# A change to a kernel

A Trainium2 kernel in raw Bass. Each change is traced through the code before it is run; then its result is given, and at the end why.

## The inputs

From the reference program:

~~~python
D_MODEL = 1024
BATCH = 1
SEQ = 1024
DEPTH = 1
HEAD_DIM = 64
A_GROUPS = ((128, 1), (512, 4), (2048, 16))
A_HEADS = 4
A_QKV_COLS = len(A_GROUPS) * 3 * A_HEADS * HEAD_DIM
A_OUT = A_HEADS * HEAD_DIM
B_Q_HEADS = 8
B_KV_HEADS = 2
B_GROUP = B_Q_HEADS // B_KV_HEADS
B_WINDOW = 128
B_Q_COLS = B_Q_HEADS * HEAD_DIM
B_KV_COLS = B_KV_HEADS * HEAD_DIM
M_HEADS = 4
M_HEAD_DIM = 128
M_Q_COLS = M_HEADS * M_HEAD_DIM
MEM_LEN = 256
IN_SPLITS = (A_QKV_COLS,
             A_QKV_COLS + B_Q_COLS,
             A_QKV_COLS + B_Q_COLS + B_KV_COLS,
             A_QKV_COLS + B_Q_COLS + 2 * B_KV_COLS)
IN_COLS = IN_SPLITS[-1] + M_Q_COLS
N_BRANCH = 3
D_FF = 2816
CONV_WIDTH = 3
ROPE_THETA = 500000.0
ROPE_DIM_FRAC = 4
BLOCK = 128
EPS = 1e-6
kernel_name = 'hybrid_dilated_swa_memory_convffn'
_drawn_inputs = setup_inputs
def setup_inputs(seed: int = 0) -> dict:
    key = jax.random.key(seed)
    ks = jax.random.split(key, 32)
    f32 = jnp.float32
    L = DEPTH
    def w(k, shape, fan_in):
        return jax.random.normal(k, shape, f32) * (fan_in ** -0.5)
    def gain(k, shape):
        return 1.0 + 0.02 * jax.random.normal(k, shape, f32)
    positions = (jax.random.randint(ks[2], (BATCH, 1), 0, 1024, dtype=jnp.int32)
                 + jnp.arange(SEQ, dtype=jnp.int32)[None, :])
    return {
        'x': jax.random.normal(ks[0], (BATCH, SEQ, D_MODEL), f32),
        'mem': jax.random.normal(ks[1], (BATCH, MEM_LEN, D_MODEL), f32),
        'positions': positions,
        'attn_norm': gain(ks[3], (L, D_MODEL)),
        'w_in': w(ks[4], (L, D_MODEL, IN_COLS), D_MODEL),
        'a_q_norm': gain(ks[5], (L, len(A_GROUPS), HEAD_DIM)),
        'a_k_norm': gain(ks[6], (L, len(A_GROUPS), HEAD_DIM)),
        'b_q_norm': gain(ks[7], (L, HEAD_DIM)),
        'b_k_norm': gain(ks[8], (L, HEAD_DIM)),
        'b_sinks': jax.random.normal(ks[9], (L, B_Q_HEADS), f32),
        'mem_norm': gain(ks[10], (L, D_MODEL)),
        'w_mem_kv': w(ks[11], (L, D_MODEL, 2 * M_Q_COLS), D_MODEL),
        'm_q_norm': gain(ks[12], (L, M_HEAD_DIM)),
        'm_k_norm': gain(ks[13], (L, M_HEAD_DIM)),
        'w_o_a': w(ks[14], (L, A_OUT, D_MODEL), A_OUT),
        'w_o_b': w(ks[15], (L, B_Q_COLS, D_MODEL), B_Q_COLS),
        'w_o_m': w(ks[16], (L, M_Q_COLS, D_MODEL), M_Q_COLS),
        'w_gate': w(ks[17], (L, D_MODEL, N_BRANCH * D_MODEL), D_MODEL),
        'b_gate': 0.01 * jax.random.normal(ks[18], (L, N_BRANCH * D_MODEL), f32),
        'w_out': w(ks[19], (L, D_MODEL, D_MODEL), D_MODEL),
        'ffn_norm': gain(ks[20], (L, D_MODEL)),
        'w_up': w(ks[21], (L, D_MODEL, 2 * D_FF), D_MODEL),
        'conv_w': w(ks[22], (L, CONV_WIDTH, 2 * D_FF), CONV_WIDTH),
        'conv_b': 0.01 * jax.random.normal(ks[23], (L, 2 * D_FF), f32),
        'w_down': w(ks[24], (L, D_FF, D_MODEL), D_FF),
    }
def setup_inputs(seed=0):
    import zlib
    import numpy as np
    out = dict(_drawn_inputs(seed))
    spreads = {}
    factors = {'attn_norm': 8.0,
     'a_q_norm': 8.0,
     'a_k_norm': 8.0,
     'b_q_norm': 8.0,
     'b_k_norm': 8.0,
     'b_sinks': 55.203,
     'mem_norm': 8.0,
     'm_q_norm': 8.0,
     'm_k_norm': 8.0,
     'b_gate': 33.767,
     'ffn_norm': 10.677,
     'conv_b': 20.917}
    for name, (base, spread) in spreads.items():
        noise = np.random.default_rng([zlib.crc32(name.encode()), seed]).standard_normal(out[name].shape)
        drawn = base * np.exp(spread * noise) if base else spread * noise
        out[name] = jnp.asarray(drawn.astype(out[name].dtype))
    for name, factor in factors.items():
        out[name] = (out[name] * factor).astype(out[name].dtype)
    return out
~~~

## The kernel

This version passes the check below. Parts that the changes do not touch are left out, as marked.

~~~python
import math
from contextlib import ExitStack
import concourse.bass as bass
import numpy as np
from concourse import mybir
F32 = mybir.dt.float32
F32R = mybir.dt.float32r
I32 = mybir.dt.int32
ALU = mybir.AluOpType
ACT = mybir.ActivationFunctionType
AX = mybir.AxisListType
P = 128
EPS = 1e-6
MASKED = 1e30
START_MIN = 3e38
ROPE_THETA = 500000.0
ROT = 16
HALF = ROT // 2
# ... lines 19 to 27 left out
JOBS = [(s, t) for s, st in enumerate(STAGES) for t in range(st[6])]
KIND = [STAGES[s][0] for s, _ in JOBS]
NJ = len(JOBS)
UNITS_OF = {"memk": 0, "memv": 0, "A": 2, "B": 4, "M": 2}
# ... lines 32 to 38 stand in the diff
    return sum(k in kinds for k in KIND[:max(upto, 0)])
QK_KINDS = ("memk", "A", "B", "M")
V_KINDS = ("memv", "A", "B")
HAS_Q = ("A", "B", "M")
HAS_K = ("memk", "A", "B")
def batches(upto):
# ... lines 45 to 50 stand in the diff
    if kind == "M":
        return True
    return t > 0 if order == 0 else (t % 2 == 1 if order == 1 else False)
# ... lines 54 to 59 stand in the diff
    if order == 1:
        return ap.rearrange("p (b i r) -> p r b i", b=2, r=4)[:, tile // 2, tile % 2, :]
    return ap.rearrange("p (i t) -> p t i", t=8)[:, tile]
def layer(nc, x, mem, positions, attn_norm, w_in, a_q_norm, a_k_norm, b_q_norm, b_k_norm, b_sinks,
          mem_norm, w_mem_kv, m_q_norm, m_k_norm, w_o_a, w_o_b, w_o_m, w_gate, b_gate, w_out,
          ffn_norm, w_up, conv_w, conv_b, w_down, out):
    S, D = x.shape[1], x.shape[2]
    NT, NK = S // P, D // P
    FF = w_down.shape[1]
    x_t = x[0].rearrange("(t p) d -> t p d", p=P)
    mem_t = mem[0].rearrange("(t p) d -> t p d", p=P)
# ... lines 71 to 73 left out
        def sb(name, shape, dt=F32, ctx=whole):
            return ctx.enter_context(nc.sbuf_tensor(name, shape, dt))
        def sem(name):
            return whole.enter_context(nc.semaphore(name))
        ps = whole.enter_context(nc.psum_tensor("ps", [P, 8, 512], F32))
        act_hi = sb("act_hi", [P, NK, S], F32R)
        act_lo = sb("act_lo", [P, NK, S], F32R)
        ident = sb("ident", [P, P])
        ident_ready = sem("ident_ready")
        half_power = sb("half_power", [P, 16])
        attn_out = sb("attn_out", [P, 10, S])
        x1, spare = attn_out[:, 0:NT, :], attn_out[:, NT:NT + 2, :]
# ... lines 86 to 89 left out
            merged = sb("merged", [P, NK, S], ctx=middle)
# ... lines 91 to 93 left out
def input_projections(nc, x_t, mem_t, positions, attn_norm, w_in, a_q_norm, a_k_norm, b_q_norm, b_k_norm,
                      b_sinks, mem_norm, w_mem_kv, m_q_norm, m_k_norm, stats_dram, ps, act_hi, act_lo,
                      ident, ident_ready, half_power, attn_out):
    NK, S = act_hi.shape[1], act_hi.shape[2]
    NX = 10
    inv_d = 1.0 / (NK * P)
    with ExitStack() as ctx:
        def sb(name, shape, dt=F32):
# ... lines 102 to 108 stand in the diff
        v_mem = sb("v_mem", [P, 2, 512])
        masks = sb("masks", [P, 4, P])
        rope_cos = sb("rope_cos", [P, 3, 8, ROT])
        rope_sin = sb("rope_sin", [P, 3, 8, ROT])
        gains = sb("gains", [P, 768])
        norm_gain = sb("norm_gain", [P, 2, NK])
        neg_sink = sb("neg_sink", [P, 8])
        row_sums = sb("row_sums", [P, 16])
# ... lines 117 to 124 left out
        prob = sb("prob", [P, 2, 2, 256])
        prob_t = sb("prob_t", [P, 2, 2, 2, P])
        square = sb("square", [P, 640])
# ... lines 128 to 133 left out
        parity = sb("parity", [P, 2])
        pos_i = sb("pos_i", [P, 3, 8], I32)
        pos_f = sb("pos_f", [P, 3, 8])
        angle = prob[:, 1, :, :].rearrange("p a b -> p (a b)")[:, 0:384].rearrange("p (s n) -> p s n", s=2)
        turns = prob_t[:, 0, :, :, :].rearrange("p e b n -> p (e b n)")[:, 0:384].rearrange("p (s n) -> p s n", s=2)
        merge = {n: sb(f"merge_{n}", [P, w]) for n, w in
                 (("max", 32), ("e", 96), ("total", 32), ("f", 96))}
        x_in = [sem(f"x_in{n}") for n in range(NX)]
# ... lines 142 to 152 stand in the diff
        v_done, turned, q_done, k_done = (sem(n) for n in ("v_done", "turned", "q_done", "k_done"))
# ... lines 154 to 160 stand in the diff
        dve_chain, act_chain, pool_chain = sem("dve_chain"), sem("act_chain"), sem("pool_chain")
        TQ, SC, PT, OB = 4, 5, 6, 7
        def proj_a(j):
            return ps[:, 2 * (j % 2), :]
# ... lines 165 to 192 stand in the diff
            j, u = UNITS[n]
# ... lines 194 to 198 left out
            return small[:, n % 2, e:e + 1], small[:, n % 2, 2 + e:3 + e]
# ... lines 200 to 211 stand in the diff
                sp.wait_ge(exp_done, last_a1)
# ... lines 213 to 218 left out
                for g in range(2):
                    sp.dma_start(stats[:, 1 + g], stats_dram[g].rearrange("(t p) c -> p t c", p=P)).then_inc(stats_in, 16)
            for n in range(8 * len(STAGES)):
                kind, _, _, col, na, nb, _ = STAGES[n // 8]
                src = w_mem_kv if kind in ("memk", "memv") else w_in
# ... lines 224 to 233 stand in the diff
            def link(ins):
                chain[0] += 1
                ins.then_inc(pool_chain, 1)
                pool.wait_ge(pool_chain, chain[0])
# ... lines 238 to 242 left out
            for m, sign, base in ((0, 1, -1), (1, 1, 0), (2, -1, 0), (3, -1, 0)):
                link(pool.affine_select(out=masks[:, m, :], in_=masks[:, m, :], compare_op=ALU.is_ge, fill=MASKED,
                                        base=base, pattern=[[sign, P]], channel_multiplier=-sign))
# ... lines 246 to 264 stand in the diff
                kind, order, g = STAGES[s][:3]
                if kind not in QK_KINDS:
# ... lines 267 to 273 left out
                                   ALU.pow).then_inc(rstd_done, 1)
# ... lines 275 to 281 stand in the diff
                    ins = pool.tensor_tensor(buf[:, h0:h1, :], buf[:, h0:h1, :],
                                             gains[:, off:off + dh].unsqueeze(1).to_broadcast([P, h1 - h0, dh]), ALU.mult)
# ... lines 284 to 295 left out
                link(pool.tensor_tensor(rope_b[:, 0:nh, HALF:ROT], buf[:, :, 0:HALF],
                                        sin[:, :, HALF:ROT].to_broadcast([P, nh, HALF]), ALU.mult))
                pool.tensor_tensor(buf[:, :, 0:ROT], rope_a[:, 0:nh, :], rope_b[:, 0:nh, :],
# ... lines 299 to 307 stand in the diff
                            split_slice(8 * (s + 1) + k)
        @block.scalar
        def _(act):
            with nc.allow_non_contiguous_dma(reason="positions and gains, once"):
                p0 = positions[0]
                act.dma_start(pos_i[:, 0, :], p0.rearrange("(t p) -> p t", p=P)).then_inc(pos_in, 16)
                for b in range(2):
                    act.dma_start(pos_i[:, 1, :].rearrange("p (r b) -> p b r", b=2)[:, b],
                                  p0.rearrange("(b i r) -> b i r", b=2, r=4)[b]).then_inc(pos_in, 16)
                act.dma_start(pos_i[:, 2, :], p0.rearrange("(i t) -> i t", t=8)).then_inc(pos_in, 16)
                for off, src in ((0, a_q_norm[0].rearrange("g d -> (g d)")), (192, a_k_norm[0].rearrange("g d -> (g d)")),
# ... lines 319 to 325 stand in the diff
                act.activation(hi[:, :, c * P:(c + 1) * P], x_slot[n].rearrange("p (k n) -> p k n", n=P),
                               ACT.Copy).then_inc(x_hi, 1)
            chain = [0]
            def link(ins):
# ... lines 330 to 353 stand in the diff
                if kind in QK_KINDS:
                    i = count(QK_KINDS, j)
                    if i >= 1:
                        act.wait_ge(ss_done, i)
# ... lines 358 to 363 stand in the diff
                    ins.then_inc(sq_done, 1)
                    if kind == "B":
# ... lines 366 to 411 left out
            def spread_factors(m, j):
                pair, half, g = merge_batch(m)
                if m == 0:
                    act.wait_ge(factors_ready, 1)
                    act.wait_ge(ss_done, count(QK_KINDS, j))
                else:
                    act.wait_ge(factor_turned, m)
                f = merge["f"][:].rearrange("p (g t h) -> p g t h", g=3, h=4)
# ... lines 420 to 437 stand in the diff
                        cast_slice(8 * (JOBS[j][0] + 1) + k)
                if j == merge_from:
# ... lines 440 to 447 left out
        def _(dve):
            chain = [0]
            def link(ins):
# ... lines 451 to 513 stand in the diff
                    return
                i = count(QK_KINDS, j)
# ... lines 516 to 642 left out
            def merge_use(m):
# ... lines 644 to 652 left out
                if g == 1:
                    src = src.rearrange("p (r b i) -> p b i r", r=4, b=2)[:, half]
                    bank, dst = (a.rearrange("p (i r) -> p i r", r=4) for a in (bank, dst))
                else:
                    src = src.rearrange("p (t i) -> p i t", t=8)[:, half * 64:(half + 1) * 64]
                    bank, dst = (a.rearrange("p (i t) -> p i t", t=8) for a in (bank, dst))
# ... lines 659 to 668 stand in the diff
                        divide(n)
# ... lines 670 to 676 stand in the diff
                for m in merge_at.get(j, ()):
                    merge_use(m)
            copy_out(NU - 2)
            copy_out(NU - 1)
# ... lines 681 to 710 stand in the diff
                    hi, lo = (m[:, k, t * P:(t + 1) * P] for m in (mem_hi, mem_lo))
# ... lines 712 to 724 left out
            def turn(j, batch):
# ... lines 726 to 735 left out
                else:
# ... lines 737 to 743 stand in the diff
                    pe.wait_ge(q_done, q)
                if k:
                    pe.wait_ge(k_done, k)
                used = sum(len(v) for jj, v in merge_at.items() if jj < j + 1)
                if used:
                    pe.wait_ge(factor_used, used)
            def score(n):
                j, u = UNITS[n]
                kind = KIND[j]
# ... lines 753 to 778 stand in the diff
                if KIND[j] == "A":
                    pe.wait_ge(exp_done, n + 1)
# ... lines 781 to 788 left out
            def weigh_values(n):
# ... lines 790 to 797 left out
                for e in range(2):
                    for b in range(first, 2):
# ... lines 800 to 803 left out
                        else:
                            c = 64 * (2 * u + e if kind == "A" else e)
                            v = v_ring[:, (j - 1 + b) % RK, c:c + 64]
                            dst = ps[64 * e:64 * e + 64, OB, 0:P]
                        ins = pe.matmul(dst, v, prob_t[:, n % 2, e, b, :], start=(b == first), stop=(b == 1))
# ... lines 809 to 814 stand in the diff
                    pe.wait_ge(factor_used, m)
                pe.wait_ge(spread_done, m + 1)
# ... lines 817 to 820 left out
            for j in range(NJ + LAG + 1):
                for k in range(8):
                    if j < NJ:
                        project(j, k)
                    if k in step_slices(j):
# ... lines 826 to 828 left out
# ... lines 829 to 835 stand in the diff
                for m in merge_at.get(j, ()):
# ... lines 837 to 840 left out
def gated_outputs(nc, w_gate, b_gate, w_o_a, w_o_b, w_o_m, ps, act_hi, act_lo, attn_out, merged):
    NK = act_hi.shape[1]
# ... lines 843 to 847 left out
        def sb(name, shape, dt=F32):
            return ctx.enter_context(nc.sbuf_tensor(name, shape, dt))
        def sem(name):
            return ctx.enter_context(nc.semaphore(name))
# ... lines 852 to 974 left out
def output_projection(nc, x_t, w_out, ffn_norm, ps, act_hi, act_lo, ident, half_power, merged, x1):
    NT, NK, D = x1.shape[1], act_hi.shape[1], x1.shape[2]
    NRAW_O = 3
    with ExitStack() as ctx:
        def sb(name, shape, dt=F32):
            return ctx.enter_context(nc.sbuf_tensor(name, shape, dt))
        def sem(name):
            return ctx.enter_context(nc.semaphore(name))
# ... lines 983 to 985 left out
        gain = sb("ffn_gain", [P, NK])
        sums = sb("x1_sums", [P, NT])
        rstd = sb("x1_rstd", [P, NT])
        wo_in = [sem(f"wo_in{n}") for n in range(NRAW_O)]
        res_in = [sem(f"res_in{t}") for t in range(NT)]
        gain_in, wo_hi_done, wo_lo_done, m_hi, m_lo = (sem(n) for n in ("gain_in", "wo_hi_done", "wo_lo_done", "m_hi", "m_lo"))
        out_done, x1_done, x1_sq, x1_ms, x1_rs, x1_scaled, x1_turned, x1_gained, h_hi, h_lo = (
            sem(n) for n in ("out_done", "x1_done", "x1_sq", "x1_ms", "x1_rs", "x1_scaled", "x1_turned", "x1_gained", "h_hi", "h_lo"))
# ... lines 994 to 998 left out
        def _(sp):
            for n in range(NS):
                half, k = n // NK, n % NK
                if n >= NRAW_O:
                    sp.wait_ge(wo_lo_done, n - NRAW_O + 1)
                sp.dma_start(wo_raw[:, n % NRAW_O, :], w_out[0, k * P:(k + 1) * P, half * 512:(half + 1) * 512]
                             ).then_inc(wo_in[n % NRAW_O], 16)
                if half:
                    sp.dma_start(x1[:, k, :], x_t[k]).then_inc(res_in[k], 16)
            with nc.allow_non_contiguous_dma(reason="one gain per partition"):
                sp.dma_start(gain[:, :], ffn_norm[0].rearrange("(k p) -> p k", p=P)).then_inc(gain_in, 16)
        @block.scalar
        def _(act):
            for n in range(NS):
                if n < NK:
                    act.activation(act_hi[:, n, :], merged[:, n, :], ACT.Copy).then_inc(m_hi, 1)
# ... lines 1015 to 1020 left out
            for t in range(NT):
# ... lines 1022 to 1024 left out
                act.activation(merged[:, t, :], x1[:, t, :], ACT.Square, accum_out=sums[:, t:t + 1]).then_inc(x1_sq, 1)
                if t >= 1:
                    high(t - 1)
            high(NT - 1)
        @block.gpsimd
        def _(pool):
            for n in range(NS):
                if n < NK:
                    pool.wait_ge(m_hi, n + 1)
                    pool.tensor_tensor(act_lo[:, n, :], merged[:, n, :], act_hi[:, n, :].bitcast(F32), ALU.subtract).then_inc(m_lo, 1)
                pool.wait_ge(wo_hi_done, n + 1)
                pool.tensor_tensor(wo_lo[:, n // NK, n % NK, :], wo_raw[:, n % NRAW_O, :],
                                   wo_hi[:, n // NK, n % NK, :].bitcast(F32), ALU.subtract).then_inc(wo_lo_done, 1)
            def low(t):
# ... lines 1039 to 1050 left out
        def _(dve):
            def gained(t):
                dve.wait_ge(x1_turned, t + 1)
                dve.tensor_tensor(merged[:, t, :].rearrange("p (k n) -> p k n", n=P),
                                  turned(t).rearrange("p (k n) -> p k n", n=P),
                                  gain[:].unsqueeze(2).to_broadcast([P, NK, P]), ALU.mult).then_inc(x1_gained, 1)
            dve.wait_ge(gain_in, 16)
            for t in range(NT):
                dve.wait_ge(res_in[t], 16)
                for half in range(2):
                    n = 2 * t + half
                    dve.wait_ge(out_done, n + 1)
                    dst = x1[:, t, half * 512:(half + 1) * 512]
                    dve.tensor_tensor(dst, ps[:, n % 4, :], dst, ALU.add).then_inc(x1_done, 1)
# ... lines 1065 to 1096 left out
    NK, S, NT = act_hi.shape[1], act_hi.shape[2], x1.shape[1]
# ... lines 1098 to 1102 left out
        def sb(name, shape, dt=F32):
            return ctx.enter_context(nc.sbuf_tensor(name, shape, dt))
        def sem(name):
            return ctx.enter_context(nc.semaphore(name))
# ... lines 1107 to 1352 left out
    for i, (shape, dtype) in enumerate(_OUTS):
# ... lines 1354 to 1358 left out
~~~

## The check

Each version is built for the chip and then run in the instruction-level simulator with its race detector on. The run must end, and the outputs must be finite and agree with the reference within bounds. A version can fail by a data race, a semaphore race, a deadlock, NaN or inf, wrong values, a read of memory that it has not written, or a refusal by the build. The simulator fills memory that was never written with NaN and refuses most reads of bytes that still belong to an earlier tile.

## Change 1, to the kernel above

~~~diff
--- before.py
+++ after.py
@@ -32,7 +32,6 @@
 UNITS = [(j, u) for j in range(NJ) for u in range(UNITS_OF[KIND[j]])]
 NU = len(UNITS)
 LAG = 2
-NRAW = 2
 RQ, RK = 3, 4
 BATCHES = {"memk": 1, "memv": 0, "A": 1, "B": 2, "M": 1}
 def count(kinds, upto):
@@ -45,6 +44,18 @@
     return sum(BATCHES[k] for k in KIND[:max(upto, 0)])
 def units_before(j):
     return sum(UNITS_OF[k] for k in KIND[:max(j, 0)])
+def raw_slot(n):
+    if n < 24:
+        first, places = 0, (0, 1, 2, 3)
+    elif n < 48:
+        first, places = 24, (0, 1, 8, 9, 10, 11)
+    else:
+        first, places = 48, (0, 1, 4, 5, 6, 7)
+    return places[(n - first) % len(places)]
+def raw_before(n):
+    return next((m for m in range(n - 1, -1, -1) if raw_slot(m) == raw_slot(n)), None)
+def raw_uses(n):
+    return sum(raw_slot(m) == raw_slot(n) for m in range(n + 1))
 def has_prev(j):
     s, t = JOBS[j]
     kind, order = STAGES[s][:2]
@@ -54,6 +65,11 @@
 def step_slices(j):
     n = UNITS_OF[KIND[j - LAG]] if 0 <= j - LAG < NJ else 0
     return {0: [], 2: [1, 4], 4: [0, 2, 4, 6]}[n]
+def slot_of(n):
+    j, u = UNITS[n]
+    return j + LAG, step_slices(j + LAG)[u]
+def units_scored(slot, k):
+    return sum(slot_of(n) <= (slot, k) for n in range(NU))
 def token_tile(ap, order, tile):
     if order == 0:
         return ap[:, tile * P:(tile + 1) * P]
@@ -102,7 +118,7 @@
             return ctx.enter_context(nc.sbuf_tensor(name, shape, dt))
         def sem(name):
             return ctx.enter_context(nc.semaphore(name))
-        w_raw = sb("w_raw", [P, NRAW, 768])
+        w_raw = sb("w_raw", [P, 2, 768])
         w_hi = sb("w_hi", [P, NK, 768], F32R)
         w_lo = sb("w_lo", [P, NK, 768], F32R)
         k_mem = sb("k_mem", [P, 4, 256])
@@ -142,11 +158,12 @@
         const_in = sem("const_in")
         pos_in = sem("pos_in")
         masks_built = sem("masks_built")
-        x_sq, x_rstd, x_scaled, x_turned, x_gained, x_hi, x_lo = (
-            sem(n) for n in ("x_sq", "x_rstd", "x_scaled", "x_turned", "x_gained", "x_hi", "x_lo"))
+        gain_in, gain_turned, gain_ready = sem("gain_in"), sem("gain_turned"), sem("gain_ready")
+        x_sq, x_rstd, x_scaled, x_turned, x_gained, x_hi, x_lo_even, x_lo_odd = (
+            sem(n) for n in ("x_sq", "x_rstd", "x_scaled", "x_turned", "x_gained", "x_hi", "x_lo_even", "x_lo_odd"))
         angles_ready, sines_ready, rope_ready = sem("angles_ready"), sem("sines_ready"), sem("rope_ready")
         sink_ready = sem("sink_ready")
-        raw_in = [sem(f"raw_in{n}") for n in range(NRAW)]
+        raw_in = [sem(f"raw_in{n}") for n in range(12)]
         w_hi_done, w_lo_done, w_used = sem("w_hi_done"), sem("w_lo_done"), sem("w_used")
         proj_done, sq_done, ss_done, rstd_done, normed, roped = (
             sem(n) for n in ("proj_done", "sq_done", "ss_done", "rstd_done", "normed", "roped"))
@@ -154,7 +171,7 @@
         scored, min_done, exp_done, prob_done, prob_turned, prob_copied, pv_done, o_done, sink_gap, sink_exp = (
             sem(n) for n in ("scored", "min_done", "exp_done", "prob_done", "prob_turned", "prob_copied",
                              "pv_done", "o_done", "sink_gap", "sink_exp"))
-        spread_done, first_scored = sem("spread_done"), sem("first_scored")
+        spread_done = sem("spread_done")
         stats_out, stats_in, shift_ready, shift_exp, factors_ready, factor_turned, factor_used = (
             sem(n) for n in ("stats_out", "stats_in", "shift_ready", "shift_exp", "factors_ready",
                              "factor_turned", "factor_used"))
@@ -165,28 +182,36 @@
         def proj_b(j):
             return ps[:, 2 * (j % 2) + 1, 0:256]
         def wide(n):
-            return ps[:, 2 * (n % 2):2 * (n % 2) + 2, :].rearrange("p b n -> p (b n)")
-        scores = ps[:, SC, :].rearrange("p (e n) -> p e n", e=2)
+            return ps[:, 4 + 2 * (n % 2):6 + 2 * (n % 2), :].rearrange("p b n -> p (b n)")
+        scores = ps[:, TQ:SC + 1, 0:256]
         prob_turn = ps[:, PT, :].rearrange("p (e b n) -> p e b n", e=2, b=2)
         last_job_of = {s: max(j for j in range(NJ) if JOBS[j][0] == s) for s in range(len(STAGES))}
-        merge_from = next(j for j in range(NJ) if KIND[j] == "B") + 4
+        merge_from = next(j for j in range(NJ) if KIND[j] == "B") + 2
         merge_at = {merge_from + 1 + i // 3: [3 * (i // 3) + n for n in range(3)] for i in range(12)}
         def merge_batch(m):
             return m // 6, (m // 3) % 2, m % 3
         x_slot = [attn_out[:, n, :] for n in range(NX)]
-        def x_low(pool, n):
-            pool.wait_ge(x_hi, n + 1)
+        gain_rows = square[0:2 * NK, 0:P]
+        squares_junk = square[:, :].bitcast(mybir.dt.bfloat16)[:, 0:NK * P]
+        def raw(n):
+            return w_raw[:, raw_slot(n), :] if raw_slot(n) < 2 else attn_out[:, raw_slot(n) - 2, :]
+        def x_split(eng, n):
+            eng.wait_ge(x_lo_even, (n + 1) // 2)
+            eng.wait_ge(x_lo_odd, n // 2)
+        def pair_of(slot):
+            return (2 * slot + 2, 2 * slot + 3) if 0 <= slot < 4 else ()
+        def x_low(eng, n):
+            eng.wait_ge(x_hi, n + 1)
             hi, lo, c = (mem_hi, mem_lo, n) if n < 2 else (act_hi, act_lo, n - 2)
-            pool.tensor_tensor(lo[:, :, c * P:(c + 1) * P], x_slot[n].rearrange("p (k n) -> p k n", n=P),
-                               hi[:, :, c * P:(c + 1) * P].bitcast(F32), ALU.subtract).then_inc(x_lo, 1)
+            eng.tensor_tensor(lo[:, :, c * P:(c + 1) * P], x_slot[n].rearrange("p (k n) -> p k n", n=P),
+                              hi[:, :, c * P:(c + 1) * P].bitcast(F32), ALU.subtract
+                              ).then_inc(x_lo_odd if n % 2 else x_lo_even, 1)
         def v_wait(eng, j):
             before = units_before(j - RK + 2)
             if before:
                 eng.wait_ge(pv_done, before)
         def count_b(n):
             return sum(KIND[j] == "B" for j, _ in UNITS[:n])
-        def count_ab(n):
-            return sum(KIND[j] != "M" for j, _ in UNITS[:n])
         def count_bm(n):
             return sum(KIND[j] != "A" for j, _ in UNITS[:n])
         def unit_stats(n, e):
@@ -200,12 +225,10 @@
         block = ctx.enter_context(nc.Block())
         @block.sync
         def _(sp):
-            for n in range(NX):
-                sp.dma_start(x_slot[n], mem_t[n] if n < 2 else x_t[n - 2]).then_inc(x_in[n], 16)
-                if n == 1:
-                    with nc.allow_non_contiguous_dma(reason="one gain per partition"):
-                        sp.dma_start(norm_gain[:, 0, :], attn_norm[0].rearrange("(k p) -> p k", p=P)).then_inc(const_in, 16)
-                        sp.dma_start(norm_gain[:, 1, :], mem_norm[0].rearrange("(k p) -> p k", p=P)).then_inc(const_in, 16)
+            for n in range(2):
+                sp.dma_start(x_slot[n], mem_t[n]).then_inc(x_in[n], 16)
+            sp.dma_start(gain_rows[0:NK, :], attn_norm[0].rearrange("(k p) -> k p", p=P)).then_inc(gain_in, 16)
+            sp.dma_start(gain_rows[NK:2 * NK, :], mem_norm[0].rearrange("(k p) -> k p", p=P)).then_inc(gain_in, 16)
             def reorder_stats():
                 last_a1 = units_before(last_job_of[3] + 1)
                 last_a2 = units_before(last_job_of[4] + 1)
@@ -224,10 +247,19 @@
                 k = n % 8
                 if n == 8 * 6:
                     reorder_stats()
-                if n >= NRAW:
-                    sp.wait_ge(w_lo_done, n - NRAW + 1)
-                sp.dma_start(w_raw[:, n % NRAW, 0:na + nb],
-                             src[0, k * P:(k + 1) * P, col:col + na + nb]).then_inc(raw_in[n % NRAW], 16)
+                if raw_before(n) is not None:
+                    sp.wait_ge(w_lo_done, raw_before(n) + 1)
+                if n // 8 == 0 and raw_slot(n) >= 2:
+                    x_split(sp, 2)
+                if n in (2, 4, 6, 8):
+                    for m in (n, n + 1):
+                        sp.dma_start(x_slot[m], x_t[m - 2]).then_inc(x_in[m], 16)
+                if n == 24 + 2:
+                    x_split(sp, NX)
+                if n == 48 + 2:
+                    sp.wait_ge(factor_used, 12)
+                sp.dma_start(raw(n)[:, 0:na + nb],
+                             src[0, k * P:(k + 1) * P, col:col + na + nb]).then_inc(raw_in[raw_slot(n)], 16)
         @block.gpsimd
         def _(pool):
             chain = [0]
@@ -246,19 +278,18 @@
             link(pool.memset(prob[:, 1, 1, 0:64], 0.0))
             pool.affine_select(out=prob[:, 1, 1, 0:64], in_=prob[:, 1, 1, 0:64], compare_op=ALU.not_equal, fill=MASKED,
                                base=0, pattern=[[-2, 64]], channel_multiplier=1).then_inc(masks_built, 1)
-            for n in range(NX):
+            def x_rms(n):
                 pool.wait_ge(x_sq, n + 1)
                 link(pool.tensor_scalar(row_rstd[:, n:n + 1], row_sums[:, n:n + 1], inv_d, EPS, ALU.mult, ALU.add))
                 pool.tensor_tensor(row_rstd[:, n:n + 1], row_rstd[:, n:n + 1], half_power[:, 0:1],
                                    ALU.pow).then_inc(x_rstd, 1)
-                if n >= 2:
-                    x_low(pool, n - 2)
-            x_low(pool, NX - 2)
-            x_low(pool, NX - 1)
+            for n in (0, 1):
+                x_rms(n)
+            x_low(pool, 0)
             def split_slice(n):
                 kind, _, _, col, na, nb, _ = STAGES[n // 8]
                 pool.wait_ge(w_hi_done, n + 1)
-                pool.tensor_tensor(w_lo[:, n % 8, 0:na + nb], w_raw[:, n % NRAW, 0:na + nb],
+                pool.tensor_tensor(w_lo[:, n % 8, 0:na + nb], raw(n)[:, 0:na + nb],
                                    w_hi[:, n % 8, 0:na + nb].bitcast(F32), ALU.subtract).then_inc(w_lo_done, 1)
             def norm_and_rope(j):
                 s, t = JOBS[j]
@@ -275,7 +306,7 @@
                 buf = qk[:, i % 2, 0:nh * dh].rearrange("p (h d) -> p h d", d=dh)
                 pool.wait_ge(normed, i + 1)
                 if i == 0:
-                    pool.wait_ge(const_in, 16 * 9)
+                    pool.wait_ge(const_in, 16 * 7)
                 parts = {"memk": ((0, 4, 640),), "A": ((0, 4, 64 * g), (4, 8, 192 + 64 * g)),
                          "B": ((0, 8, 384), (8, 10, 448)), "M": ((0, 4, 512),)}[kind]
                 for h0, h1, off in parts:
@@ -299,9 +330,15 @@
                                    ALU.add).then_inc(roped, 1)
             for k in range(8):
                 split_slice(k)
+            for n in pair_of(0):
+                x_rms(n)
             for j in range(NJ + LAG + 1):
+                for n in pair_of(j + 1):
+                    x_rms(n)
                 if 0 <= j - 1 < NJ:
                     norm_and_rope(j - 1)
+                for n in pair_of(j)[:1]:
+                    x_low(pool, n)
                 for s in last_job_of:
                     if last_job_of[s] == j and s + 1 < len(STAGES):
                         for k in range(8):
@@ -319,7 +356,6 @@
                                  (384, b_q_norm[0]), (448, b_k_norm[0]), (512, m_q_norm[0]), (640, m_k_norm[0])):
                     act.dma_start(gains[:, off:off + src.shape[0]], src.partition_broadcast(P)).then_inc(const_in, 16)
                 act.dma_start(neg_sink[:, :], b_sinks[0].partition_broadcast(P)).then_inc(const_in, 16)
-            junk = ps[:, PT:OB + 1, :].rearrange("p b n -> p (b n)")
             def x_high(n):
                 act.wait_ge(x_gained, n + 1)
                 hi, c = (mem_hi, n) if n < 2 else (act_hi, n - 2)
@@ -330,24 +366,23 @@
                 chain[0] += 1
                 ins.then_inc(act_chain, 1)
                 act.wait_ge(act_chain, chain[0])
-            for n in range(NX):
+            def x_square(n):
                 act.wait_ge(x_in[n], 16)
                 if n >= 1:
                     act.wait_ge(x_sq, n)
-                act.activation(junk, x_slot[n], ACT.Square, accum_out=row_sums[:, n:n + 1]).then_inc(x_sq, 1)
-                if n >= 2:
-                    x_high(n - 2)
-            x_high(NX - 2)
-            x_high(NX - 1)
-            act.wait_ge(angles_ready, 1)
-            sines = angle
-            act.activation(turns[:, :, :], sines, ACT.Sin).then_inc(sines_ready, 1)
+                before = count(QK_KINDS, (n - 2) // 2 - 1)
+                if before:
+                    act.wait_ge(ss_done, before)
+                act.activation(squares_junk, x_slot[n], ACT.Square, accum_out=row_sums[:, n:n + 1]).then_inc(x_sq, 1)
+            def sines():
+                act.wait_ge(angles_ready, 1)
+                act.activation(turns[:, :, :], angle[:, :, :], ACT.Sin).then_inc(sines_ready, 1)
             def cast_slice(n):
                 _, _, _, col, na, nb, _ = STAGES[n // 8]
-                act.wait_ge(raw_in[n % NRAW], 16 * (n // NRAW + 1))
+                act.wait_ge(raw_in[raw_slot(n)], 16 * raw_uses(n))
                 if n >= 8:
                     act.wait_ge(w_used, n - 7)
-                act.activation(w_hi[:, n % 8, 0:na + nb], w_raw[:, n % NRAW, 0:na + nb], ACT.Copy).then_inc(w_hi_done, 1)
+                act.activation(w_hi[:, n % 8, 0:na + nb], raw(n)[:, 0:na + nb], ACT.Copy).then_inc(w_hi_done, 1)
             def squares(j):
                 kind = KIND[j]
                 act.wait_ge(proj_done, j + 1)
@@ -358,6 +393,8 @@
                     spreads = sum(len(v) for jj, v in merge_at.items() if jj <= j)
                     if spreads:
                         act.wait_ge(factor_turned, spreads)
+                    if j < 4:
+                        act.wait_ge(x_sq, min(2 * j + 6, NX))
                     ins = act.activation(square[:, 0:512], proj_a(j), ACT.Square)
                     if kind == "B":
                         ins = act.activation(square[:, 512:640], proj_b(j)[:, 0:128], ACT.Square)
@@ -420,18 +457,33 @@
                 act.activation(square[:, 0:512].rearrange("p (t e d) -> p t e d", t=4, e=2),
                                f[:, g, 4 * half:4 * half + 4, 2 * pair:2 * pair + 2].unsqueeze(3).to_broadcast([P, 4, 2, 64]),
                                ACT.Copy).then_inc(spread_done, 1)
+            act.wait_ge(gain_turned, 1)
+            act.activation(norm_gain[:].rearrange("p a k -> p (a k)"), ps[:, OB, 0:2 * NK], ACT.Copy).then_inc(gain_ready, 1)
+            for n in (0, 1):
+                x_square(n)
+            for n in (0, 1):
+                x_high(n)
             for k in range(8):
                 cast_slice(k)
+            for n in pair_of(0):
+                x_square(n)
             n = 0
             for j in range(NJ + LAG + 1):
                 if 0 <= j - 1 < NJ:
                     squares(j - 1)
+                for m in pair_of(j + 1):
+                    x_square(m)
+                if j == 4:
+                    sines()
                 for k in range(8):
                     if k in step_slices(j):
                         exps(n)
                         if n >= 1:
                             copy_probs(n - 1)
                         n += 1
+                    if k == 4:
+                        for m in pair_of(j):
+                            x_high(m)
                     if k == 5 and 0 <= j - 1 < NJ:
                         copy_q(j - 1)
                     if j in last_job_of.values() and JOBS[j][0] + 1 < len(STAGES):
@@ -451,63 +503,61 @@
                 chain[0] += 1
                 ins.then_inc(dve_chain, 1)
                 dve.wait_ge(dve_chain, chain[0])
-            dve.wait_ge(const_in, 16 * 9)
             def x_scale(n):
                 dve.wait_ge(x_rstd, n + 1)
                 dve.tensor_scalar(x_slot[n], x_slot[n], row_rstd[:, n:n + 1], None, ALU.mult).then_inc(x_scaled, 1)
             def x_gain(n):
                 dve.wait_ge(x_turned, n + 1)
+                if n == 0:
+                    dve.wait_ge(gain_ready, 1)
                 g = norm_gain[:, 1 if n < 2 else 0, :].unsqueeze(2).to_broadcast([P, NK, P])
                 dve.tensor_tensor(x_slot[n].rearrange("p (k n) -> p k n", n=P),
                                   wide(n).rearrange("p (k n) -> p k n", n=P), g, ALU.mult).then_inc(x_gained, 1)
-            for n in range(NX):
-                x_scale(n)
-                if n >= 1:
-                    x_gain(n - 1)
-            x_gain(NX - 1)
-            link(dve.tensor_scalar(neg_sink[:, :], neg_sink[:, :], -1.0, None, ALU.mult))
-            dve.wait_ge(masks_built, 1)
-            link(dve.tensor_reduce(parity[:, 1:2], prob[:, 1, 1, 0:64], AX.X, ALU.add))
-            link(dve.tensor_scalar(parity[:, 0:1], parity[:, 1:2], -1.0, MASKED, ALU.mult, ALU.add))
-            own = masks[:, 3, :].rearrange("p (i h) -> p h i", h=2)
-            for h in range(2):
-                ins = dve.tensor_scalar(own[:, h, :], own[:, h, :], parity[:, h:h + 1], None, ALU.max)
-                if h == 0:
-                    link(ins)
-            link(ins)
-            dve.wait_ge(pos_in, 16 * 4)
-            link(dve.tensor_copy(pos_f[:], pos_i[:]))
-            freqs = np.exp(np.arange(HALF, dtype=np.float32) * np.float32(-2.0 * math.log(ROPE_THETA) / ROT))
-            cosine = angle[:, 0, :].rearrange("p (o f) -> p o f", f=HALF)
-            sine = angle[:, 1, :].rearrange("p (o f) -> p o f", f=HALF)
-            for f in range(HALF):
-                for part in (cosine, sine):
-                    ins = dve.tensor_scalar(part[:, :, f], pos_f[:].rearrange("p o t -> p (o t)"), float(freqs[f]), None, ALU.mult)
-                    link(ins)
-            magic = 1.5 * 2.0 ** 23
-            two_pi = 2.0 * math.pi
-            part1 = 6.28125
-            part2 = 507.0 / 262144.0
-            part3 = two_pi - part1 - part2
-            link(dve.tensor_scalar(turns[:, 0, :], angle[:, 0, :], 1.0 / two_pi, 0.25, ALU.mult, ALU.add))
-            link(dve.tensor_scalar(turns[:, 0, :], turns[:, 0, :], magic, None, ALU.add))
-            link(dve.tensor_scalar(turns[:, 1, :], angle[:, 1, :], 1.0 / two_pi, magic, ALU.mult, ALU.add))
-            link(dve.tensor_scalar(turns[:, :, :], turns[:, :, :], -magic, None, ALU.add))
-            for part in (part1, part2, part3):
-                link(dve.scalar_tensor_tensor(out=angle[:, :, :], in0=turns[:, :, :], scalar=-part, in1=angle[:, :, :],
-                                              op0=ALU.mult, op1=ALU.add))
-            link(dve.tensor_scalar(angle[:, 0, :], angle[:, 0, :], math.pi / 2, None, ALU.add))
-            dve.tensor_scalar(angle[:, :, :], angle[:, :, :], 3.1415925, -3.1415925, ALU.min, ALU.max).then_inc(angles_ready, 1)
-            dve.wait_ge(sines_ready, 1)
-            cos_v = turns[:, 0, :].rearrange("p (o f) -> p o f", f=HALF)
-            sin_v = turns[:, 1, :].rearrange("p (o f) -> p o f", f=HALF)
-            rc = rope_cos[:].rearrange("p o t f -> p (o t) f")
-            rs = rope_sin[:].rearrange("p o t f -> p (o t) f")
-            link(dve.tensor_copy(rc[:, :, 0:HALF], cos_v))
-            link(dve.tensor_copy(rc[:, :, HALF:ROT], cos_v))
-            link(dve.tensor_scalar(rs[:, :, 0:HALF], sin_v, -1.0, None, ALU.mult))
-            dve.tensor_copy(rs[:, :, HALF:ROT], sin_v).then_inc(rope_ready, 1)
-            dve.wait_ge(rope_ready, 1)
+            def tables():
+                dve.wait_ge(const_in, 16 * 7)
+                link(dve.tensor_scalar(neg_sink[:, :], neg_sink[:, :], -1.0, None, ALU.mult))
+                dve.wait_ge(masks_built, 1)
+                link(dve.tensor_reduce(parity[:, 1:2], prob[:, 1, 1, 0:64], AX.X, ALU.add))
+                link(dve.tensor_scalar(parity[:, 0:1], parity[:, 1:2], -1.0, MASKED, ALU.mult, ALU.add))
+                own = masks[:, 3, :].rearrange("p (i h) -> p h i", h=2)
+                for h in range(2):
+                    ins = dve.tensor_scalar(own[:, h, :], own[:, h, :], parity[:, h:h + 1], None, ALU.max)
+                    if h == 0:
+                        link(ins)
+                link(ins)
+                dve.wait_ge(pos_in, 16 * 4)
+                link(dve.tensor_copy(pos_f[:], pos_i[:]))
+                freqs = np.exp(np.arange(HALF, dtype=np.float32) * np.float32(-2.0 * math.log(ROPE_THETA) / ROT))
+                cosine = angle[:, 0, :].rearrange("p (o f) -> p o f", f=HALF)
+                sine = angle[:, 1, :].rearrange("p (o f) -> p o f", f=HALF)
+                for f in range(HALF):
+                    for part in (cosine, sine):
+                        ins = dve.tensor_scalar(part[:, :, f], pos_f[:].rearrange("p o t -> p (o t)"), float(freqs[f]), None, ALU.mult)
+                        link(ins)
+                magic = 1.5 * 2.0 ** 23
+                two_pi = 2.0 * math.pi
+                part1 = 6.28125
+                part2 = 507.0 / 262144.0
+                part3 = two_pi - part1 - part2
+                link(dve.tensor_scalar(turns[:, 0, :], angle[:, 0, :], 1.0 / two_pi, 0.25, ALU.mult, ALU.add))
+                link(dve.tensor_scalar(turns[:, 0, :], turns[:, 0, :], magic, None, ALU.add))
+                link(dve.tensor_scalar(turns[:, 1, :], angle[:, 1, :], 1.0 / two_pi, magic, ALU.mult, ALU.add))
+                link(dve.tensor_scalar(turns[:, :, :], turns[:, :, :], -magic, None, ALU.add))
+                for part in (part1, part2, part3):
+                    link(dve.scalar_tensor_tensor(out=angle[:, :, :], in0=turns[:, :, :], scalar=-part, in1=angle[:, :, :],
+                                                  op0=ALU.mult, op1=ALU.add))
+                link(dve.tensor_scalar(angle[:, 0, :], angle[:, 0, :], math.pi / 2, None, ALU.add))
+                dve.tensor_scalar(angle[:, :, :], angle[:, :, :], 3.1415925, -3.1415925, ALU.min, ALU.max).then_inc(angles_ready, 1)
+                dve.wait_ge(sines_ready, 1)
+                cos_v = turns[:, 0, :].rearrange("p (o f) -> p o f", f=HALF)
+                sin_v = turns[:, 1, :].rearrange("p (o f) -> p o f", f=HALF)
+                rc = rope_cos[:].rearrange("p o t f -> p (o t) f")
+                rs = rope_sin[:].rearrange("p o t f -> p (o t) f")
+                link(dve.tensor_copy(rc[:, :, 0:HALF], cos_v))
+                link(dve.tensor_copy(rc[:, :, HALF:ROT], cos_v))
+                link(dve.tensor_scalar(rs[:, :, 0:HALF], sin_v, -1.0, None, ALU.mult))
+                dve.tensor_copy(rs[:, :, HALF:ROT], sin_v).then_inc(rope_ready, 1)
+                dve.wait_ge(rope_ready, 1)
             def normalise(j):
                 kind = KIND[j]
                 if kind not in QK_KINDS:
@@ -659,10 +709,25 @@
                 dve.tensor_tensor(src, bank, src, ALU.mult).then_inc(factor_used, 1)
                 dve.wait_ge(factor_used, m + 1)
                 link(dve.tensor_tensor(dst, dst, src, ALU.add))
+            for n in (0, 1):
+                x_scale(n)
+            for n in (0, 1):
+                x_gain(n)
+            x_low(dve, 1)
+            for n in pair_of(0):
+                x_scale(n)
             n = 0
             for j in range(NJ + LAG + 1):
                 if 0 <= j - 1 < NJ:
                     normalise(j - 1)
+                for m in pair_of(j + 1):
+                    x_scale(m)
+                for m in pair_of(j):
+                    x_gain(m)
+                for m in pair_of(j)[1:]:
+                    x_low(dve, m)
+                if j == 4:
+                    tables()
                 for k in range(8):
                     if k in step_slices(j):
                         minima(n)
@@ -670,7 +735,7 @@
                         if n >= 2:
                             copy_out(n - 2)
                         n += 1
-                    if k == 7 and 0 <= j - 1 < NJ:
+                    if 0 <= j - 1 < NJ and k == (7 if KIND[j - 1] == "B" else 5):
                         copy_k(j - 1)
                 if j == merge_from:
                     merge_factors()
@@ -681,30 +746,37 @@
         @block.tensor
         def _(pe):
             pe.wait_ge(ident_ready, 1)
-            for n in range(NX):
+            pe.wait_ge(gain_in, 32)
+            pe.transpose(ps[:, OB, 0:2 * NK], gain_rows, ident[0:2 * NK, 0:2 * NK]).then_inc(gain_turned, 1)
+            def turn_x(n):
                 pe.wait_ge(x_scaled, n + 1)
                 if n >= 2:
                     pe.wait_ge(x_gained, n - 1)
+                    keys = count(HAS_K, (n - 2) // 2 - 1)
+                    if keys:
+                        pe.wait_ge(k_done, keys)
+                elif n == 1:
+                    pe.wait_ge(gain_ready, 1)
                 for k in range(NK):
                     ins = pe.transpose(wide(n)[:, k * P:(k + 1) * P], x_slot[n][:, k * P:(k + 1) * P], ident[:])
                 ins.then_inc(x_turned, 1)
+            for n in (0, 1):
+                turn_x(n)
             def project(j, k):
                 s, t = JOBS[j]
                 kind, order, _, _, na, nb, tiles = STAGES[s]
                 n = 8 * s + k
                 if k == 0:
                     if kind in ("memk", "memv"):
-                        pe.wait_ge(x_lo, 2)
+                        x_split(pe, 2)
                     elif s == 2:
-                        pe.wait_ge(x_lo, 3 + t)
+                        x_split(pe, 3 + t)
                     if j >= 2:
                         if count(QK_KINDS, j - 1):
                             pe.wait_ge(sq_done, count(QK_KINDS, j - 1))
                             pe.wait_ge(normed, count(QK_KINDS, j - 1))
                         if count(V_KINDS, j - 1):
                             pe.wait_ge(v_done, count(V_KINDS, j - 1))
-                    else:
-                        pe.wait_ge(x_gained, NX)
                 if t == 0:
                     pe.wait_ge(w_lo_done, n + 1)
                 if kind in ("memk", "memv"):
@@ -737,7 +809,11 @@
                     for b in range(4):
                         ins = pe.transpose(bank[:, b, :], buf[:, b * P:(b + 1) * P], ident[:])
                 ins.then_inc(turned, 1)
+            def scores_read(n):
+                if n >= 1:
+                    pe.wait_ge(exp_done if KIND[UNITS[n - 1][0]] == "M" else min_done, n)
             def bank_free(j, batch):
+                scores_read(units_scored(j + 1, 5 if batch == 0 else 7))
                 q = count(HAS_Q, j + (1 if batch else 0))
                 k = count(HAS_K, j)
                 if q:
@@ -753,26 +829,24 @@
                 if kind != "M" or u == 0:
                     pe.wait_ge(q_done, count(HAS_Q, j) + 1)
                     pe.wait_ge(k_done, count(HAS_K, j) + (kind != "M"))
-                if n >= 1:
-                    if KIND[UNITS[n - 1][0]] == "M":
-                        pe.wait_ge(exp_done, n)
-                    else:
-                        pe.wait_ge(min_done, n)
+                scores_read(n)
+                slot, k = slot_of(n)
+                pe.wait_ge(q_done, count(HAS_Q, slot if k > 5 else slot - 1))
+                pe.wait_ge(k_done, count(HAS_K, slot - 1))
+                used = sum(len(v) for jj, v in merge_at.items() if jj < slot)
+                if used:
+                    pe.wait_ge(factor_used, used)
                 for e in range(2):
                     if kind == "M":
                         h = 2 * u + e
                         ins = pe.matmul(scores[:, e, :], q_ring[:, j % RQ, h, :], k_mem[:, h, :], start=True, stop=True)
                         continue
-                    if e == 1:
-                        pe.wait_ge(first_scored, count_ab(n) + 1)
                     rows = slice(64 * e, 64 * e + 64)
                     q = q_ring[rows, j % RQ, u, :]
                     kk = u if kind == "A" else 0
                     if has_prev(j):
                         pe.matmul(scores[:, e, 0:P], q, k_ring[rows, (j - 1) % RK, kk, :], start=True, stop=True)
                     ins = pe.matmul(scores[:, e, P:256], q, k_ring[rows, j % RK, kk, :], start=True, stop=True)
-                    if e == 0:
-                        ins.then_inc(first_scored, 1)
                 ins.then_inc(scored, 1)
             def turn_probs(n):
                 j = UNITS[n][0]
@@ -809,6 +883,7 @@
                 ins.then_inc(pv_done, 1)
             def turn_factors(m, j):
                 pair, half, g = merge_batch(m)
+                scores_read(units_scored(j, 7))
                 pe.wait_ge(q_done, count(HAS_Q, j))
                 pe.wait_ge(k_done, count(HAS_K, j))
                 if m:
@@ -829,7 +904,11 @@
                         if n >= 2:
                             weigh_values(n - 2)
                         n += 1
+                    if k in (3, 4) and pair_of(j):
+                        turn_x(pair_of(j)[k - 3])
                     if k == 5 and 0 <= j - 1 < NJ:
+                        if j <= 4:
+                            pe.wait_ge(x_gained, min(2 * j + 3, NX))
                         turn(j - 1, 0)
                     if k == 7 and 0 <= j - 1 < NJ:
                         turn(j - 1, 1)
~~~

### Trace

1. The diff, in order.
- `raw_slot`, `raw_before`, `raw_uses` replace `NRAW`: 12 raw places, two in `w_raw`, ten in `attn_out`.
- `slot_of`, `units_scored`: schedule helpers.
- Semaphores: `gain_in`, `gain_turned`, `gain_ready`, `x_lo_even`, `x_lo_odd`; `first_scored` and `x_lo` go.
- `wide(n)` moves to banks 4-7; `scores` becomes banks 4 and 5, 256 columns each; `merge_from` moves from B+4 to B+2.
- `gain_rows` and bf16 `squares_junk` lie in `square`.
- SP: gains as rows, x tiles between weight slices, raw slices into `attn_out`.
- Pool, ACT, DVE, PE: x tiles 2-9 are handled in job slots 0-3; `tables()` and `sines()` at slot 4; `copy_k` at k=5 except for B.
- PE: new waits in `bank_free`, `score`, `turn_factors`.

2. Gains. DMAs fill `square[0:16,0:128]`; PE waits `gain_in` 32, both DMAs at 16, and transposes [16,128] to [128,16] with `ident[0:16,0:16]` in bank 7. Rows 0-7 are attn and 8-15 mem, matching `norm_gain[:, 0/1]`. ACT waits `gain_turned`, copies, and only then writes junk to `square`. PE writes bank 7 again in `turn_x(1)`, after `gain_ready`. DVE waits `gain_ready` at n=0. `const_in` now has six gains plus the sink, 7 DMAs, matching 16*7.

3. Is `square` shared safely? Junk is 1024 bf16 = 2048 of 2560 bytes. `x_square(6)` runs in slot 1 with before = count(QK, 1) = 1: it waits `ss_done` 1, so the sum of job 0 has read. `x_square(8)` waits 2. `squares(0)` waits `x_sq` 6, and 0..5 are issued by slot 0; `squares(1)` waits 8; 6 and 7 were issued in slot 1. `squares(4)` has no such wait, but ACT already passed `x_gained` 10 in `x_high(9)`, which follows `x_rstd` 10 and `x_sq` 10. The accumulator output `row_sums` stays fp32, and a bf16 SBUF output is legal for ScalarE.

4. Raw places. Slices 0-3 take 0,1,2,3; slice 2 lands in `attn_out[:,0]`, which is x slot 0. `x_split(sp, 2)` waits even 1, odd 1: tiles 0 and 1 have had their last reader. Slice 4 waits `w_lo_done` 1. Slices 18, 19, 22, 23 use attn 0,1; A's outputs come after job 4, which needs `w_lo_done` 24. Slice 26 goes to attn 6 after `x_split(sp, 10)`, even 5, odd 5. Slice 24 has `raw_before` 20, slice 48 has 42, slice 54 has 48. Slices 50-53 go to attn 2-5 after `factor_used` 12, when all merge sources have been read. The lines that place B's and M's outputs are left out. `raw_uses` gives the cumulative count on each semaphore, and each reuse waits for the earlier slice to be consumed, so two DMAs never share one count in flight, the hazard the Trainium skill's "DMA: Bandwidth & Descriptors" describes.

5. Do x tiles deadlock in slots 0-3? Slot 1: ACT `squares(0)`, then `x_square(6,7)` waits `ss_done` 1 from DVE `normalise(0)`. Pool's `x_rms(6,7)` precedes `norm_and_rope(0)`; `ss_done` comes from DVE before it needs `rstd_done`. The square of job 0 does not depend on Pool's later work, so the chain is DVE sum, ACT square, Pool x, Pool rstd, DVE normalise.
PE turns tiles 4, 5 at k=3,4; `x_scaled` came in slot 0. ACT's casts 8-11 before `x_high` need `w_used` 1-4, which PE gives at k=0..3. Slice 12 waits `w_lo_done` 9, and Pool reaches it after `x_low(4)`, needing only `x_hi` 5. That closes. x loads for 8, 9 sit at slice 8, needing `w_lo_done` 5, granted before the loop.

6. Bank sharing by `wide`. Tile 4 overwrites banks 4,5 after `x_gained` 3 (tile 2 read). `turn(0,0)` waits `x_gained` 5, so tile 4 is read; tile 6 waits `k_done` 1, so `copy_k(0)` has read the turn bank. Slot 3: tile 8 waits `k_done` 2. Slot 4 waits `x_gained` 10, before any score or prob turn. Projections keep banks 0-3, so dropping the `x_gained` NX wait leaves nothing open.

7. `x_lo` users. PE at job 4 waits `x_split(3)`: even 2, odd 1, tiles 0,1,2. Job 11 waits 10: even 5, odd 5. Pool alone increments even and DVE alone odd, so no increment can substitute for another.

8. Scores. `first_scored` kept two row tiles from writing one bank at the same time; now e=0 writes bank 4 and e=1 bank 5, so different row tiles use different banks, which meets the rule in "PSUM — Partial Sum Buffer" in the Trainium skill that they not access one bank at the same time. Bank 4 is also TQ. `turn(j,0)` runs in slot j+1 at k=5 and waits for units up to (j+1,5). Unit 0 is at (6,1): `count(HAS_Q, 5)` = 1 and `count(HAS_K, 5)` = 3, available after slot 5. Middle, slot 31 with B: the k=6 unit waits q of job 30, copied by ACT at k=5; k only through job 29, since `turn(30,1)` comes at k=7. For the last M unit, slot 45, counts saturate. `scores_read` takes `exp_done` for M; ACT's `exps` at k=4 precedes `copy_q` at k=5. No cycle.

9. Could `copy_k` at k=5 lose an ordering? For A and memk slots, DVE has unit work at 0,2,4,6 only when job slot-2 is B, and then slot-1 is B or M. Nothing lies between k=5 and k=7, so the queue is the same.

10. Tables at slot 4. They write `prob[:,1]` and `prob_t[:,0]`; the first unit is in slot 6. DVE waits `sines_ready` and `rope_ready` before `normalise(4)`, so the first rope use and the first `minima` follow. ACT reaches `sines()` after `squares(3)`, which is memv, without needing DVE's later work.

11. Merge at B+2 = slot 30. Last A units are in slot 29; their `copy_out` happens at units 2 later, slot 30 k=0 and k=2, before `merge_factors()`. SP reaches slice 48 after slice 47, whose `raw_before` 41 needs `w_lo_done` 42 in slot 27; the stats then wait on A's exps in slot 29. Merges run in slots 31-34 and M's casts in slot 35, so `factor_used` 12 is reachable. `turn_factors` waits `scores_read(units_scored(j, 7))`, and a later score waits `factor_used` 3, 6, 9, 12. Does `spread_factors(3)` overwrite `square` before job 31's sum? ACT's `exps` in slot 32 follow minima issued after `normalise(31)`, which orders it.

12. No fault stands in the printed lines. The riskiest new access is the score in bank 4, shared with the turn bank; `scores_read` in `bank_free` and the `q_done`, `k_done` waits in `score` close it. Remaining doubt lies in the left-out readers of `scores` and placement of B and M outputs. The forecast is a pass.

Verdict before the run: it passes the check (chance of passing: 77 in 100).

### Result

The version failed with a data race.

~~~text
RaceCondition: Single-core race (core 0)
WRITE(attn_out) without proper synchronization with prior op READ(attn_out) which is DVE instruction #634, but this WRITE is only synchronized with DVE instructions through #633. The current op is SDMA packets on HWDGE queue of SP (qSPDynamicHW) engines 0,1,2,3,4,5,6,7,8,9,10,11,12,13,14,15 (#70 on engine 0).
Prior Instruction I-3521 : DVE TensorTensor wait:S[factor_used]>=12 out=[dt.float32@attn_out_set+1536:[[10240, 128], [1, 512]]] in=[dt.float32@attn_out_set+1536:[[10240, 128], [1, 512]], dt.float32@attn_out_set+5184:[[10240, 128], [1, 64], [128, 8]]] op=AluOpType.add  update:S[dve_chain]++1
Current Instruction I-178 :  SP DMACopy out=[dt.float32@attn_out_set+5120:[[10240, 128], [1, 512]]] in=[dt.float32@in_w_in_dram_set+2296832:[[3584, 128], [1, 512]]] queue=qSPDynamicHW mode=Copy oob_is_err=True cce_op=AluOpType.bypass single_packet=False ant_dge_precooked=True  update:S[raw_in7]+=16
~~~

## Trying a fix

The message sets a write of `attn_out` at element 5120, 512 wide, by SP against DVE #634, an add that reads from element 5184. With rows of 1024, both lie in `attn_out[:, 5]`. The write increments `raw_in7`, so it is slice 53, whose raw place is 7. The add is the last merge's (m = 11): `factor_used` 12 is incremented by the multiply before it, and the add signals only `dve_chain`. The new `sp.wait_ge(factor_used, 12)` therefore covers DVE through #633 only, and step 5 of the trace does not hold in 4; it is step 4 that takes the multiply for the last reader. SP needs the completion of add 11. Earlier adds are already awaited through `link`. The other printed `factor_used` waits are PE's and protect the bank, which the multiply reads last.

~~~diff
--- before.py
+++ after.py
@@ -172,5 +172,5 @@
             sem(n) for n in ("scored", "min_done", "exp_done", "prob_done", "prob_turned", "prob_copied",
                              "pv_done", "o_done", "sink_gap", "sink_exp"))
-        spread_done = sem("spread_done")
+        spread_done, merge_added = sem("spread_done"), sem("merge_added")
         stats_out, stats_in, shift_ready, shift_exp, factors_ready, factor_turned, factor_used = (
             sem(n) for n in ("stats_out", "stats_in", "shift_ready", "shift_exp", "factors_ready",
@@ -258,5 +258,5 @@
                     x_split(sp, NX)
                 if n == 48 + 2:
-                    sp.wait_ge(factor_used, 12)
+                    sp.wait_ge(merge_added, 1)
                 sp.dma_start(raw(n)[:, 0:na + nb],
                              src[0, k * P:(k + 1) * P, col:col + na + nb]).then_inc(raw_in[raw_slot(n)], 16)
@@ -709,5 +709,10 @@
                 dve.tensor_tensor(src, bank, src, ALU.mult).then_inc(factor_used, 1)
                 dve.wait_ge(factor_used, m + 1)
-                link(dve.tensor_tensor(dst, dst, src, ALU.add))
+                ins = dve.tensor_tensor(dst, dst, src, ALU.add)
+                if m == 11:
+                    ins.then_inc(merge_added, 1)
+                    dve.wait_ge(merge_added, 1)
+                else:
+                    link(ins)
             for n in (0, 1):
                 x_scale(n)
~~~

The last add now raises `merge_added`, and SP waits for it before slices 50 to 53. DVE issues that add only after its waits on the earlier ones, so one count covers all merges. DVE keeps its own wait, and `chain[0]` still matches `dve_chain`. The add runs in slot 34, before the casts of slot 35, so no cycle arises. One semaphore is added. The remaining risk is a later fault in the placement of the B or M outputs, which is likely sound. Chance of passing: 87 in 100.

The patched version stopped with an error in the simulator.

~~~text
RuntimeError: Attempt to wait on semaphore #175 tap0_done1 but uncleared and last updated by pool_chain
~~~

### A second try, on top of the first

The run shows no race at `attn_out` now; the first fault is gone, and one that it may have hidden shows. The message says that `tap0_done1` has number 175, which `pool_chain` used before it and which is uncleared. Recounted, `input_projections` takes 75 semaphores after `ident_ready`, so the version before the change took 61: ten more for `raw_in`, three for the gains, one for `x_lo`, one for `merge_added`, less `first_scored`. Likely the later phases exhausted the unused numbers and received a freed one. A repair can bring the count back to 61, without losing an order. Each place in `attn_out` can count its x tile and its later slices on one `x_in`: `x_split` separates them. One `setup_steps` can count the gain, angle and merge steps, which follow each other strictly.

~~~diff
--- before.py
+++ after.py
@@ -159,10 +159,10 @@
         pos_in = sem("pos_in")
         masks_built = sem("masks_built")
-        gain_in, gain_turned, gain_ready = sem("gain_in"), sem("gain_turned"), sem("gain_ready")
+        gain_in, setup_steps = sem("gain_in"), sem("setup_steps")
         x_sq, x_rstd, x_scaled, x_turned, x_gained, x_hi, x_lo_even, x_lo_odd = (
             sem(n) for n in ("x_sq", "x_rstd", "x_scaled", "x_turned", "x_gained", "x_hi", "x_lo_even", "x_lo_odd"))
-        angles_ready, sines_ready, rope_ready = sem("angles_ready"), sem("sines_ready"), sem("rope_ready")
+        rope_ready = sem("rope_ready")
         sink_ready = sem("sink_ready")
-        raw_in = [sem(f"raw_in{n}") for n in range(12)]
+        raw_in = [sem(f"raw_in{n}") for n in range(2)] + x_in
         w_hi_done, w_lo_done, w_used = sem("w_hi_done"), sem("w_lo_done"), sem("w_used")
         proj_done, sq_done, ss_done, rstd_done, normed, roped = (
@@ -172,5 +172,5 @@
             sem(n) for n in ("scored", "min_done", "exp_done", "prob_done", "prob_turned", "prob_copied",
                              "pv_done", "o_done", "sink_gap", "sink_exp"))
-        spread_done, merge_added = sem("spread_done"), sem("merge_added")
+        spread_done = sem("spread_done")
         stats_out, stats_in, shift_ready, shift_exp, factors_ready, factor_turned, factor_used = (
             sem(n) for n in ("stats_out", "stats_in", "shift_ready", "shift_exp", "factors_ready",
@@ -258,5 +258,5 @@
                     x_split(sp, NX)
                 if n == 48 + 2:
-                    sp.wait_ge(merge_added, 1)
+                    sp.wait_ge(setup_steps, 5)
                 sp.dma_start(raw(n)[:, 0:na + nb],
                              src[0, k * P:(k + 1) * P, col:col + na + nb]).then_inc(raw_in[raw_slot(n)], 16)
@@ -376,9 +376,9 @@
                 act.activation(squares_junk, x_slot[n], ACT.Square, accum_out=row_sums[:, n:n + 1]).then_inc(x_sq, 1)
             def sines():
-                act.wait_ge(angles_ready, 1)
-                act.activation(turns[:, :, :], angle[:, :, :], ACT.Sin).then_inc(sines_ready, 1)
+                act.wait_ge(setup_steps, 3)
+                act.activation(turns[:, :, :], angle[:, :, :], ACT.Sin).then_inc(setup_steps, 1)
             def cast_slice(n):
                 _, _, _, col, na, nb, _ = STAGES[n // 8]
-                act.wait_ge(raw_in[raw_slot(n)], 16 * raw_uses(n))
+                act.wait_ge(raw_in[raw_slot(n)], 16 * (raw_uses(n) + (1 if raw_slot(n) >= 2 else 0)))
                 if n >= 8:
                     act.wait_ge(w_used, n - 7)
@@ -458,6 +458,6 @@
                                f[:, g, 4 * half:4 * half + 4, 2 * pair:2 * pair + 2].unsqueeze(3).to_broadcast([P, 4, 2, 64]),
                                ACT.Copy).then_inc(spread_done, 1)
-            act.wait_ge(gain_turned, 1)
-            act.activation(norm_gain[:].rearrange("p a k -> p (a k)"), ps[:, OB, 0:2 * NK], ACT.Copy).then_inc(gain_ready, 1)
+            act.wait_ge(setup_steps, 1)
+            act.activation(norm_gain[:].rearrange("p a k -> p (a k)"), ps[:, OB, 0:2 * NK], ACT.Copy).then_inc(setup_steps, 1)
             for n in (0, 1):
                 x_square(n)
@@ -510,5 +510,5 @@
                 dve.wait_ge(x_turned, n + 1)
                 if n == 0:
-                    dve.wait_ge(gain_ready, 1)
+                    dve.wait_ge(setup_steps, 2)
                 g = norm_gain[:, 1 if n < 2 else 0, :].unsqueeze(2).to_broadcast([P, NK, P])
                 dve.tensor_tensor(x_slot[n].rearrange("p (k n) -> p k n", n=P),
@@ -548,6 +548,6 @@
                                                   op0=ALU.mult, op1=ALU.add))
                 link(dve.tensor_scalar(angle[:, 0, :], angle[:, 0, :], math.pi / 2, None, ALU.add))
-                dve.tensor_scalar(angle[:, :, :], angle[:, :, :], 3.1415925, -3.1415925, ALU.min, ALU.max).then_inc(angles_ready, 1)
-                dve.wait_ge(sines_ready, 1)
+                dve.tensor_scalar(angle[:, :, :], angle[:, :, :], 3.1415925, -3.1415925, ALU.min, ALU.max).then_inc(setup_steps, 1)
+                dve.wait_ge(setup_steps, 4)
                 cos_v = turns[:, 0, :].rearrange("p (o f) -> p o f", f=HALF)
                 sin_v = turns[:, 1, :].rearrange("p (o f) -> p o f", f=HALF)
@@ -711,6 +711,6 @@
                 ins = dve.tensor_tensor(dst, dst, src, ALU.add)
                 if m == 11:
-                    ins.then_inc(merge_added, 1)
-                    dve.wait_ge(merge_added, 1)
+                    ins.then_inc(setup_steps, 1)
+                    dve.wait_ge(setup_steps, 5)
                 else:
                     link(ins)
@@ -753,5 +753,5 @@
             pe.wait_ge(ident_ready, 1)
             pe.wait_ge(gain_in, 32)
-            pe.transpose(ps[:, OB, 0:2 * NK], gain_rows, ident[0:2 * NK, 0:2 * NK]).then_inc(gain_turned, 1)
+            pe.transpose(ps[:, OB, 0:2 * NK], gain_rows, ident[0:2 * NK, 0:2 * NK]).then_inc(setup_steps, 1)
             def turn_x(n):
                 pe.wait_ge(x_scaled, n + 1)
@@ -762,5 +762,5 @@
                         pe.wait_ge(k_done, keys)
                 elif n == 1:
-                    pe.wait_ge(gain_ready, 1)
+                    pe.wait_ge(setup_steps, 2)
                 for k in range(NK):
                     ins = pe.transpose(wide(n)[:, k * P:(k + 1) * P], x_slot[n][:, k * P:(k + 1) * P], ident[:])
~~~

The function again takes 61 semaphores, as in the passing version, so later phases should receive the same numbers. `setup_steps` counts PE 1, ACT 2, DVE 3, ACT 4 and the last add 5; each increment follows the waits or increments below it. An `attn_out` slice now waits for 16 more, the x tile's share, which landed before SP passed `x_split`. The new risks are a left-out use of a removed name and a fault in the phases not yet run. Chance of passing: 86 in 100.

The patched version passed the check.

The pass bears out the 14 fewer semaphores and the later signal, but tests no hunk alone and ran on no chip. The patch cures both faults; SP gives up only a start beside the last add. Try 1's "step 5 of the trace does not hold in 4" is wrong: step 4 is false. DVE too waits on `factor_used`, before each add. That later phases ran out of numbers was guessed from left-out lines.

## Why change 1 failed

A semaphore vouches only for the instruction that increments it and for what that instruction orders before it. The Trainium skill's "Trainium Architecture — The Big Picture" calls unsynced concurrent access to the same memory a real hazard. Before the change, `w_raw[:, n % NRAW, 0:na + nb]` was the only weight target, so no weight load touched a merge source. A chip could add weights in place of attention values, and only timing would prevent it (not run).

The second fault has its own rule: a semaphore handed on from a closed phase keeps its old count unless it is cleared, so its new owner cannot rely on a wait on it. That comes from the simulator's refusal in the second run. The skill's page gives a NeuronCore 256 semaphores; some are reserved, and where a closed phase's numbers are not cleared the rest are a budget over the whole program. If the guess about later phases is right, the kernel before the change kept within that budget. The runs do not show whether change 1 alone exceeded that, or only with the semaphore that try 1 added.

The trace in hindsight. Step 4 went wrong: "Slices 50-53 go to attn 2-5 after `factor_used` 12, when all merge sources have been read." It took the semaphore's name for its meaning and never looked at which instruction increments it. Change 1's diff prints the deciding lines together as context: the product that signals, the DVE wait, then the add that reads `src` once more. The same wait value releases both SP and the add. That was readable beforehand.

Step 11 checked only that `factor_used` 12 is reachable, which concerns deadlock and not the last reader. Step 12's "No fault stands in the printed lines" was therefore false: it named bank 4 as the riskiest access and missed the new DMA target in `attn_out`.

Step 1 left the ten more of `raw_in` out of its list of semaphores and gave no total. The change adds 13 in `input_projections`, and try 1 added one more without weighing the number in its forecast. The patched version returns to the old total by counting, on shared semaphores (`setup_steps` and the ten `x_in`), events that already follow each other. How near the limit the later phases come could not be read from the printed lines.

To carry over. When a change lets a DMA reuse a buffer behind an existing semaphore, find the instruction that increments it and check that every earlier read or write of the buffer, on any engine, has completed by that increment or is ordered before the DMA in another way. Count the semaphores that the change or its repair adds, too.
